# A change to a kernel

A Trainium2 kernel in raw Bass. Each change is traced through the code before it is run; then its result is given, and at the end why.

## The inputs

From the reference program:

~~~python
D_MODEL = 2048
BATCH = 1
SEQ = 512
DEPTH = 1
D_MIX = D_MODEL
N_MIXERS = 4
D_GROUP = D_MIX // N_MIXERS
HEAD_DIM = 128
N_HEADS = D_GROUP // HEAD_DIM
CHUNK = 128
CONV_WIDTH = 3
POOL_WINDOWS = (2, 4, 8, 16)
N_POOL = len(POOL_WINDOWS)
D_IN_PROJ = D_GROUP + 2 * D_GROUP + 3 * D_GROUP + D_GROUP
N_EXPERT_GROUPS = 4
EXPERTS_PER_GROUP = 8
N_EXPERTS = N_EXPERT_GROUPS * EXPERTS_PER_GROUP
TOP_K = 2
D_EXPERT = 768
MOE_BLOCK = 128
EPS = 1e-6
kernel_name = "hybrid_fourier_sgu_conv_pool_hmoe_encoder"
_drawn_inputs = setup_inputs
def setup_inputs(seed: int = 0) -> dict:
    key = jax.random.key(seed)
    ks = jax.random.split(key, 20)
    f32 = jnp.float32
    L = DEPTH
    def nrm(k, shape, scale):
        return jax.random.normal(k, shape, f32) * scale
    return {
        "x": nrm(ks[0], (BATCH, SEQ, D_MODEL), 1.0),
        "mix_norm": 1.0 + nrm(ks[1], (L, D_MODEL), 0.02),
        "w_in": nrm(ks[2], (L, D_MODEL, D_IN_PROJ), D_MODEL ** -0.5),
        "w_fourier": nrm(ks[3], (L, D_GROUP, D_GROUP), D_GROUP ** -0.5),
        "w_spatial": nrm(ks[4], (L, N_HEADS, CHUNK, CHUNK), CHUNK ** -0.5),
        "b_spatial": 1.0 + nrm(ks[5], (L, N_HEADS, CHUNK), 0.1),
        "conv_w": nrm(ks[6], (L, CONV_WIDTH, D_GROUP), CONV_WIDTH ** -0.5),
        "w_pool": nrm(ks[7], (L, N_POOL, HEAD_DIM, HEAD_DIM), HEAD_DIM ** -0.5),
        "pool_scale": 1.0 + nrm(ks[8], (L, D_GROUP), 0.1),
        "out_norm": 1.0 + nrm(ks[9], (L, N_MIXERS, D_GROUP), 0.02),
        "w_out": nrm(ks[10], (L, D_MIX, D_MODEL), D_MIX ** -0.5),
        "ffn_norm": 1.0 + nrm(ks[11], (L, D_MODEL), 0.02),
        "w_group": nrm(ks[12], (L, D_MODEL, N_EXPERT_GROUPS), D_MODEL ** -0.5),
        "b_group": nrm(ks[13], (L, N_EXPERT_GROUPS), 0.01),
        "w_router": nrm(ks[14], (L, D_MODEL, N_EXPERTS), D_MODEL ** -0.5),
        "b_router": nrm(ks[15], (L, N_EXPERTS), 0.01),
        "w_gate": nrm(ks[16], (L, N_EXPERTS, D_MODEL, D_EXPERT), D_MODEL ** -0.5),
        "w_up": nrm(ks[17], (L, N_EXPERTS, D_MODEL, D_EXPERT), D_MODEL ** -0.5),
        "w_down": nrm(ks[18], (L, N_EXPERTS, D_EXPERT, D_MODEL), D_EXPERT ** -0.5),
        "final_norm": 1.0 + nrm(ks[19], (D_MODEL,), 0.02),
    }
def setup_inputs(seed=0):
    import zlib
    import numpy as np
    out = dict(_drawn_inputs(seed))
    spreads = {}
    factors = {'ffn_norm': 2.684, 'b_group': 5.406, 'b_router': 6.74, 'final_norm': 2.912}
    for name, (base, spread) in spreads.items():
        noise = np.random.default_rng([zlib.crc32(name.encode()), seed]).standard_normal(out[name].shape)
        drawn = base * np.exp(spread * noise) if base else spread * noise
        out[name] = __import__('jax').numpy.asarray(drawn.astype(out[name].dtype))
    for name, factor in factors.items():
        out[name] = (out[name] * factor).astype(out[name].dtype)
    return out
~~~

## The kernel

This version passes the check below. Parts that the changes do not touch are left out, as marked.

~~~python
from contextlib import ExitStack
import concourse.bass as bass
import numpy as np
from concourse import mybir
F32 = mybir.dt.float32
F32R = mybir.dt.float32r
I32 = mybir.dt.int32
U32 = mybir.dt.uint32
ALU = mybir.AluOpType
ACT = mybir.ActivationFunctionType
AX = mybir.AxisListType
P = 128
# ... lines 13 to 26 left out
EG = 8
E = G * EG
DE = 768
HF = DE // 2
FT = DE // P
SLOTS = 64
NSPLIT = T // SLOTS - 1
OVER = 2 * T // SLOTS
NA = 2 * NT
BIG = 1e30
NOBODY = 512
FAR = 8192.0
UK = 4
NU = KT // UK
CHUNKS = (0, 2, 1, 6, 4, 5, 3)
GROUPS = (0, 1, 3, 2)
FOURIER, SPATIAL, POOLING, CONV = range(4)
IN_UNITS = NCH * NU
UNITS = IN_UNITS + NT * NU
RAW = 3
QK = KT // 2
DK = FT // 2
PARTS = 6
RING = 5
TILES = E * PARTS
PAIRS = E // 2
OVER_PAIRS = OVER // 2
FINAL = 768
HALF = D // 2
LAST = ((0, 0, 3), (0, 3, 6), (1, 0, 3), (1, 3, 5), (1, 5, 6))
SUMS = ((0, 0), (0, 1), (0, 2), (0, 3), (1, 0), (1, 1), (1, 2), (1, 3))
ADDS = ((0, 0), (0, 1), (0, 2), (0, 3), (1, 0), (1, 1), (1, 2), (1, 3))
# ... lines 59 to 64 stand in the diff
NCOL = C_CONV + 3 * NH
X_PIECES = ((0, 1), (1, 2), (2, 4), (4, 8), (8, 12), (12, 16))
def x_piece(k):
    return [first <= k < last for first, last in X_PIECES].index(True)
def stored(chunk):
    return NH * max(chunk - 1, min(chunk, 1))
def build(nc, x, w_in, w_fourier, b_spatial, w_pool, w_out, ffn_norm, w_group, b_group, w_router, b_router,
          w_gate, w_up, w_down, final_norm, x_turned, columns, spatial_turned, dft_seq, dft_head, edge_scale, out):
    ctx = ExitStack()
    with ctx:
        def sem(name):
            return ctx.enter_context(nc.semaphore(name))
        KB = 256
        R = 32 * KB
        with ExitStack() as first:
            _, split_h, split_w0, split_w1 = [first.enter_context(nc.sbuf_tensor(f"split_{name}", [P, R], F32R))
                                              for name in ("x", "h", "w0", "w1")]
        regions = [ctx.enter_context(nc.sbuf_tensor(f"region_{name}", [P, n], F32))
                   for name, n in (("x", R), ("h", R), ("w0", R), ("w1", R), ("rest", 53200 - 4 * R))]
        ps = ctx.enter_context(nc.psum_tensor("banks", [P, 8, 512], F32))
        x2_dram = nc.dram_tensor("x2_rows", (T, D), F32).ap()
        def at(off, *dims):
            n = int(np.prod(dims))
            r = min(off // R, 4)
            off -= r * R
            v = regions[r][:, off:off + n]
            if len(dims) == 2:
                v = v.rearrange("p (a b) -> p a b", a=dims[0])
            if len(dims) == 3:
                v = v.rearrange("p (a b c) -> p a b c", a=dims[0], b=dims[1])
            if len(dims) == 4:
                v = v.rearrange("p (a b c d) -> p a b c d", a=dims[0], b=dims[1], c=dims[2])
# ... lines 97 to 131 left out
        before = at(o, P); o += P
# ... lines 133 to 143 left out
        part = at(o, NT, 4); o += 4 * NT
# ... lines 145 to 153 left out
        slot = at(o, NT, 2); o += NA
# ... lines 155 to 171 left out
        back = [split_w0[:, o:o + T] for o in (16 * KB, 18 * KB)]
        final_row = at(W0 + 20 * KB, D)
        pick = split_w0[:, 28 * KB:32 * KB].rearrange("p (a b) -> p a b", a=NA)
        hTe = at(W1 + 24 * KB, KT, SLOTS)
        act = at(W1 + 28 * KB, HF)
        aT = at(W1 + 28 * KB + HF, HF // P, P)
        gained = at(RAWS, NT, FINAL)
        junk3 = [at(H + t * 4 * KB, HALF) for t in range(6)]
        junk4 = at(RAWS + 16 * KB, D)
        o = W1 + 24 * KB
        prod = at(o, NT, G, EG); o += NT * E
        both = at(o, 2, NT, E); o += NT * 2 * E
        lg_bias = at(o, NT, G + E); o += NT * (G + E)
        slot_far = at(o, 2, NT); o += NA
        full = at(o, 2, NT, E); o += 2 * NT * E
        A = at(o, NT, E); o += NT * E
        tot = at(o, NT, E); o += NT * E
        Q = at(o, NT, E); o += NT * E
        t1 = at(o, NT, E); o += NT * E
        les = at(o, NT, EG); o += NT * EG
        les2 = at(o, NT, EG); o += NT * EG
        r8 = at(o, NT, EG); o += NT * EG
        oh = at(o, 2, NT, EG); o += 2 * NT * EG
        ohg = at(o, NT, G); o += NT * G
        lgm = at(o, NT, G); o += NT * G
        r4 = at(o, NT, G); o += NT * G
        v4 = at(o, 12, NT); o += 12 * NT
        extra = at(o, E); o += E
        over_end = at(o, E); o += E
        over_v = at(o, E); o += E
        assert o <= Z, (o, Z)
# ... lines 203 to 210 stand in the diff
        def y_rows(y, b, c):
            g = b ^ c
            return y[c][g * SLOTS:(g + 1) * SLOTS, :].rearrange("p (a b) -> p a b", a=2)
        win_v = w_in[0].rearrange("(k p) n -> p k n", p=P)
        wout_v = w_out[0].rearrange("(k p) n -> p k n", p=P)
        x2_v = x2_dram.rearrange("(t p) n -> p t n", p=P)
        wg_v = w_gate[0].rearrange("e (p k) n -> e p k n", k=KT)
        wu_v = w_up[0].rearrange("e (p k) n -> e p k n", k=KT)
        wdn_v = w_down[0].rearrange("e (q p k) n -> e q p k n", q=2, p=P)
        x_v = x[0].rearrange("(t p) n -> p t n", p=P)
        xT_v = x_turned.rearrange("(k p) t -> p k t", p=P)
        out_v = out[0].rearrange("(t p) n -> p t n", p=P)
        xT_landed = [sem(f"xT_landed{j}") for j in range(len(X_PIECES))]
        raw0_landed, cols_landed = [sem(f"raw0_landed{j}") for j in range(2)], sem("cols_landed")
        early_landed = [sem(f"early_landed{t}") for t in range(NT)]
        x_back = [sem(f"x_back{t}") for t in range(NT)]
        head_landed, edges_landed, gain_landed = sem("head_landed"), sem("edges_landed"), sem("gain_landed")
        dft_landed, wf_landed, mixw_landed = sem("dft_landed"), sem("wf_landed"), sem("mixw_landed")
        router_landed = sem("router_landed")
        raw_landed = [sem(f"raw_landed{r}") for r in range(RAW)]
        final_landed = sem("final_landed")
        tile_landed = [sem(f"tile_landed{s}") for s in range(RING + 1)]
        last_landed = [sem(f"last_landed{k}") for k in range(len(LAST))]
        last_down, last_hi, last_lo = sem("last_down"), sem("last_hi"), sem("last_lo")
        last_sum, last_added, f_redone, f_pre = sem("last_sum"), sem("last_added"), sem("f_redone"), sem("f_pre")
        over_landed = [sem(f"over_landed{s}") for s in range(PARTS)]
        tile_used = sem("tile_used")
        consts = sem("consts")
        x_sq, x_rms, x_rinv = sem("x_sq"), sem("x_rms"), sem("x_rinv")
        rstd_ps, rstd_ready = sem("rstd_ps"), sem("rstd_ready")
        ht_hi, ht_lo = sem("ht_hi"), sem("ht_lo")
        w_hi_ready, w0_lo, w_ready, w_used = sem("w_hi_ready"), sem("w0_lo"), sem("w_ready"), sem("w_used")
# ... lines 243 to 264 left out
        hte_ps, hte_ready = sem("hte_ps"), sem("hte_ready")
        silu_ready, act_ready = sem("silu_ready"), sem("act_ready")
        at_ps, at_ready = sem("at_ps"), sem("at_ready")
        tokens_ready = sem("tokens_ready")
        m_hi_ready, m_lo_ready, back_ready = sem("m_hi_ready"), sem("m_lo_ready"), sem("back_ready")
        comb_ps, comb_added = sem("comb_ps"), sem("comb_added")
# ... lines 271 to 278 left out
        def _(sp):
            def raw_unit(u):
                c, q = divmod(u, NU)
# ... lines 282 to 292 left out
            def raw0_piece(part, landed):
                sp.dma_start(raw[0][:, part, :], win_v[:, part, 0:DG]).then_inc(landed, 16)
# ... lines 295 to 339 left out
            x_rows(2)
            raw_unit(33)
            raw_unit(34)
            x_rows(3)
            def weight(expert, part, slot, landed):
                if part < 4:
                    src = (wg_v, wu_v)[part // 2]
                    q = part % 2
                    sp.dma_start(ring_gu[slot], src[expert, :, q * QK:(q + 1) * QK, :]).then_inc(landed, 16)
                else:
                    sp.dma_start(ring_down[slot], wdn_v[expert, part - 4]).then_inc(landed, 16)
            def tile(n):
                s = slot_of(n)
                weight(*nth_tile(n), s, tile_landed[s])
            def save_columns(n):
                sp.wait_ge(x2_stored, NT * n + NT)
                sp.dma_start(x2_v[:, :, n * 512:(n + 1) * 512], x_sb[:, :, n * 512:(n + 1) * 512]).then_inc(x2_saved[0], 16)
            raw_unit(35)
            raw_unit(36)
            save_columns(0)
            for u in (37, 38):
                raw_unit(u)
            sp.wait_ge(y_normed, KT)
            tile(0)
            for u in (39, 40):
                raw_unit(u)
            save_columns(1)
            for u in range(41, UNITS):
                raw_unit(u)
            save_columns(2)
            sp.wait_ge(w_ready, UNITS)
            tile(1)
# ... lines 372 to 390 stand in the diff
                            q, k = first // DK, slice(first % DK, (last - 1) % DK + 1)
                            sp.dma_start(ring_last[slot_of(n)][:, first:last, :],
                                         wdn_v[E - 1, q, :, k, c * HALF:(c + 1) * HALF]).then_inc(last_landed[piece], 16)
                else:
                    tile(n)
                if n == 2 * RING + 1:
                    sp.wait_ge(over_ready, 1)
                    sp.dma_start(final_row, final_norm.rearrange("(a n) -> a n", a=1).to_broadcast([P, D]))\
                        .then_inc(final_landed, 16)
            n_over = sp.value_load(over_i[0:1, OVER:OVER + 1], min_val=0, max_val=OVER)
            with sp.If(n_over > 0):
                with sp.Fori(0, OVER_PAIRS) as j:
                    for b in (0, 1):
                        expert = sp.value_load(over_i[0:1, bass.ds(j * 2 + b, 1)], min_val=0, max_val=E - 1)
                        for part in range(PARTS):
                            done = j * (2 * PARTS) + (TILES + PARTS * b)
                            sp.wait_ge(tile_used, done if part < PARTS - 1 else done + 1)
                            weight(expert, part, part % RING, over_landed[part])
                sp.wait_ge(tile_used, TILES + OVER * PARTS)
            for t in range(NT):
                if t in (1, 2):
                    sp.wait_ge(out_ready, t + 1)
                    sp.wait_ge(out_rest_ready, t + 1)
                    sp.dma_start(out_v[:, t, :], x_sb[:, t, :]).then_inc(out_saved, 16)
                else:
                    sp.wait_ge(out_ready, t + 1)
                    sp.dma_start(out_v[:, t, FINAL:], x_sb[:, t, FINAL:]).then_inc(out_saved, 16)
                    sp.wait_ge(out_rest_ready, t + 1)
                    sp.dma_start(out_v[:, t, 0:FINAL], x_sb[:, t, 0:FINAL]).then_inc(out_saved, 16)
            sp.wait_ge(out_saved, 16 * (NT + 2))
        @block.gpsimd
        def _(pool):
# ... lines 423 to 467 left out
            for u in range(6, UNITS):
# ... lines 469 to 489 left out
            pool.wait_ge(w_used, UNITS)
# ... lines 491 to 494 left out
            for i in range(PAIRS):
                gather(i, first=(i == 0))
            n_over = pool.value_load(over_i[0:1, OVER:OVER + 1], min_val=0, max_val=OVER)
            with pool.If(n_over > 0):
                with pool.Fori(PAIRS, PAIRS + OVER_PAIRS) as i:
                    gather(i)
                pool.wait_ge(rows_gathered, 16 * (PAIRS + OVER_PAIRS))
                pool.wait_ge(comb_added, 4 * (E + OVER))
            pool.wait_ge(rows_gathered, 16 * PAIRS)
            pool.wait_ge(final_landed, 16)
            pool.wait_ge(tile_used, TILES - 4)
# ... lines 506 to 509 left out
        def _(ae):
# ... lines 511 to 532 left out
            for t in range(NT):
                if t < NT - 1:
                    ae.wait_ge(z_ps, 3 + t + 1)
                else:
                    ae.wait_ge(w_used, 2 * NU)
                a.activation(v_rows[:, t, :], ps[:, 4 + t, :], ACT.Gelu, scale=stat[:, 8 + t:9 + t]).then_inc(v_gelu, 1)
            def squares(nth, group, done, count):
                for m in range(NH):
                    ae.wait_ge(done, count + m + 1)
# ... lines 542 to 547 left out
            def split_high(nth):
                ae.wait_ge(w_used, IN_UNITS - NU + nth + 1)
                for m in range(NH):
                    ae.wait_ge(y_normed, NH * nth + m + 1)
                    a.activation(y_hi[:, NH * nth + m, :], yT[:, NH * GROUPS[nth] + m, :], ACT.Copy).then_inc(y_hi_split, 1)
# ... lines 553 to 574 left out
            def square_x2(n, t):
# ... lines 576 to 579 left out
                a.activation(junk2[j % 2], x_sb[:, t, n * 512:(n + 1) * 512], ACT.Square,
                             accum_out=part[:, t, n:n + 1]).then_inc(x2_sq, 1)
# ... lines 582 to 604 left out
            def store_high(e, i, b):
                ae.wait_ge(tile_used, e * PARTS + PARTS)
# ... lines 607 to 610 left out
            def silu(e, i, b, s, earlier=0):
                ae.wait_ge(tile_used, e * PARTS + (2 - earlier))
                ae.wait_ge(plan_read, i * 9 + 9)
                a.activation(act, ps[:, 0, 0:HF], ACT.Silu, scale=planned[:, s, 3 + 2 * b:4 + 2 * b]).then_inc(silu_ready, 1)
            for e in range(E):
                i, b = divmod(e, 2)
                silu(e, i, b, i % 2, 2 if e == E - 1 else 0)
                if b:
                    if i:
                        ae.wait_ge(comb_ps, i * 8)
                    if i < PAIRS - 1:
# ... lines 622 to 624 left out
            ae.wait_ge(tile_used, TILES - 2)
# ... lines 626 to 634 left out
            def square_first(t, done, count):
                a.activation(junk3[t], x_sb[:, t, 0:HALF], ACT.Square, accum_out=stat[:, 12 + t:13 + t]).then_inc(done, 1)
                ae.wait_ge(done, count)
                a.activation(stat[:, 16 + t:17 + t], stat[:, 12 + t:13 + t], ACT.Identity, bias=eps, scale=1.0 / D)\
                    .then_inc(done, 1)
                ae.wait_ge(done, count + 1)
# ... lines 641 to 647 left out
            with ae.If(n_over > 0):
                with ae.Fori(PAIRS, PAIRS + OVER_PAIRS) as i:
# ... lines 650 to 654 left out
                ae.wait_ge(comb_added, 4 * (E + OVER))
# ... lines 656 to 676 left out
            rms_last(2)
            scale_rest(1)
            rms_last(3)
            scale_rest(2)
            scale_rest(3)
        @block.tensor
        def _(pe):
            t_ = nc.tensor
            def w_in_step(u, kk, m):
                c, q = divmod(u, NU)
                k, s, cols_m = q * UK + kk, u % 2, slice(m * P, (m + 1) * P)
                if c == 1:
                    for h, w in ((h_hi, w_hi), (h_hi, w_lo), (h_lo, w_hi)):
                        mm = t_.matmul(ps[:, 4 + m, :], h[:, k, cols_m], w[s][:, kk, :],
                                       start=(k == 0 and w is w_hi and h is h_hi), stop=(k == KT - 1 and h is h_lo))
                    return mm
                for w, h in ((w_hi, h_hi), (w_hi, h_lo), (w_lo, h_hi)):
                    mm = t_.matmul(ps[:, 4 * (c % 2) + m, :], w[s][:, kk, cols_m], h[:, k, :],
                                   start=(k == 0 and w is w_hi and h is h_hi), stop=(k == KT - 1 and w is w_lo))
                return mm
            def w_in_unit(u):
                if u > 1:
                    pe.wait_ge(w_ready, u + 1)
                if u % NU < NU - 1:
                    for kk in range(UK):
                        if u == 1:
                            pe.wait_ge(w0_lo, UK + kk + 1)
                        if u < 3:
                            pe.wait_ge(ht_lo, 4 * u + kk + 1)
                        for m in range(4):
                            mm = w_in_step(u, kk, m)
                else:
# ... lines 709 to 715 stand in the diff
                        if m < 3:
                            mm.then_inc(z_ps, 1)
                mm.then_inc(w_used, 1)
            def w_in_pass(kk, w, h):
                for m in range(4):
                    mm = t_.matmul(ps[:, m, :], w[0][:, kk, m * P:(m + 1) * P], h[:, kk, :],
                                   start=(kk == 0 and w is w_hi and h is h_hi), stop=False)
                return mm
            def rstd_rows():
                pe.wait_ge(x_rinv, 1)
                pe.wait_ge(consts, 2)
                for t in range(NT):
                    mm = t_.matmul(ps[:, 7, t * P:(t + 1) * P], stat[:, 8 + t:9 + t].to_broadcast([P, P]), ident,
                                   start=True, stop=True)
                mm.then_inc(rstd_ps, 1)
            for kk in range(UK):
                pe.wait_ge(w_hi_ready, kk + 1)
                pe.wait_ge(ht_hi, kk + 1)
                w_in_pass(kk, w_hi, h_hi)
                pe.wait_ge(ht_lo, kk + 1)
                w_in_pass(kk, w_hi, h_lo)
                pe.wait_ge(w0_lo, kk + 1)
                mm = w_in_pass(kk, w_lo, h_hi)
            mm.then_inc(w_used, 1)
            for u in (1, 2, 3):
                w_in_unit(u)
            z_parity = z_four.rearrange("p h (a i r) -> p h a i r", a=2, r=2)
            def head_dft(s):
                if s >= 2:
                    pe.wait_ge(ab_stored, s - 1)
                for h in range(NH):
                    c = (h % 2) * 2 * HD
                    mm = t_.matmul(ps[:, 2 * (s % 2) + h // 2, c:c + 2 * HD], z_parity[:, h, s // 2, :, s % 2], dfth,
                                   start=True, stop=True)
                mm.then_inc(ab_ps, 1)
            def seq_dft(h, bank):
                for r in (0, 1):
                    half = ps[:, bank, r * (T // 2):(r + 1) * (T // 2)]
                    for c in (0, 1):
                        for a in (0, 1):
                            s = 2 * a + r
                            mm = t_.matmul(half, ab[:, s, h, c * HD:(c + 1) * HD], dft[:, c, s, :],
                                           start=(c == 0 and a == 0), stop=(c == 1 and a == 1))
                mm.then_inc(ft_ps, 1)
            def fourier_out(m):
                for k in range(NH):
                    mm = t_.matmul(ps[:, m, :], wf[:, k, m * P:(m + 1) * P], fT[:, k, :],
                                   start=(k == 0), stop=(k == NH - 1))
                mm.then_inc(yf_ps, 1)
            def mix(h):
                pe.wait_ge(yf_stored, h + 1)
                for n in range(NT):
                    mm = t_.matmul(ps[:, h, n * P:(n + 1) * P], v_rows[:, n, h * HD:(h + 1) * HD], wsT[:, h, :],
                                   start=True, stop=True)
                mm.then_inc(mix_ps, 1)
            def mean_square(nth, bank):
                if nth < CONV:
                    pe.wait_ge(sq_summed, 3 * nth + 3)
# ... lines 774 to 779 stand in the diff
            head_dft(0)
            head_dft(1)
            w_in_unit(5)
            head_dft(2)
            head_dft(3)
            w_in_unit(6)
            pe.wait_ge(dft_landed, 16)
            pe.wait_ge(ab_stored, NT)
            seq_dft(0, 0)
            seq_dft(1, 1)
            w_in_unit(7)
            pe.wait_ge(ft_stored, 2)
            w_in_unit(8)
            pe.wait_ge(v_gelu, NT)
            seq_dft(2, 4)
            seq_dft(3, 5)
            w_in_unit(9)
            w_in_unit(10)
            w_in_unit(11)
            pe.wait_ge(ft_stored, NH)
            w_in_unit(12)
            pe.wait_ge(z_stored, stored(3))
            pe.wait_ge(wf_landed, 16)
            fourier_out(0)
            fourier_out(1)
            w_in_unit(13)
            fourier_out(2)
            fourier_out(3)
            w_in_unit(14)
            pe.wait_ge(mixw_landed, 48)
            for h in range(NH):
                mix(h)
# ... lines 812 to 835 left out
            def out_step(u, kk, t):
                n, q = divmod(u - IN_UNITS, NU)
# ... lines 838 to 842 left out
            def out_unit(u):
                n, q = divmod(u - IN_UNITS, NU)
# ... lines 845 to 851 left out
                else:
                    if n == 0:
                        pe.wait_ge(y_lo_split, KT)
                    for t in range(NT):
                        for kk in range(UK):
                            mm = out_step(u, kk, t)
                        mm.then_inc(*((xo_ps, 1) if t < NT - 1 else (w_used, 1)))
# ... lines 859 to 863 left out
                mm.then_inc(w_used, 1)
# ... lines 865 to 927 left out
            def plan(i, first=False):
                if first:
                    pe.wait_ge(half_ready, 1)
                else:
                    pe.wait_ge(pick_ready, i + 1)
                for j in range(NA):
                    if first and j == NA // 2:
                        pe.wait_ge(pick_ready, 1)
                    mm = t_.matmul(ps[:, 5, 0:6], pick[:, j, :], asg_split[:, j // 2, j % 2, :],
                                   start=(j == 0), stop=(j == NA - 1))
                mm.then_inc(plan_ps, 1)
            def transpose_rows(i, b):
                pe.wait_ge(rows_gathered, i * 16 + 16)
                pe.sem_inc(turns, 1)
                r = slice(b * SLOTS, (b + 1) * SLOTS)
                by_k = hg[r, :].rearrange("p (c k) -> p k c", k=KT)
                for k in range(KT):
                    c = (k % 8) * SLOTS
                    mm = t_.transpose(ps[:, 2 + k // 8, c:c + SLOTS], by_k[:, k, :], ident[r, r])
                    if k % 8 == 7:
                        mm.then_inc(hte_ps, 1)
            def combine(i, t):
                if t == 0:
                    pe.wait_ge(back_ready, i * 2 + 2)
                for c in (0, 1):
                    if t == 0:
                        pe.wait_ge(m_lo_ready, i * 4 + (3 + c))
                    if t:
                        pe.wait_ge(comb_added, i * 8 + (2 * t - 1 + c))
                    for n in (0, 1):
                        for y in (m_hi, m_lo):
                            mm = t_.matmul(ps[:, 2 + 2 * c + n, :], back[c][:, t * P:(t + 1) * P],
                                           y[c][:, n * 512:(n + 1) * 512], start=(y is m_hi), stop=(y is m_lo))
                    mm.then_inc(comb_ps, 1)
            def sum_last(nth):
                c, t = SUMS[nth]
                if nth >= 3:
                    pe.wait_ge(last_added, added(*SUMS[nth - 3]))
                for n in (0, 1):
                    for y in (m_hi, m_lo):
                        mm = t_.matmul(ps[:, 2 + 2 * (nth % 3) + n, :], back[n][:, t * P:(t + 1) * P],
                                       y[n][:, c * 512:(c + 1) * 512], start=(y is m_hi), stop=(y is m_lo))
# ... lines 970 to 976 stand in the diff
                                j = 2 * c + n
                                mm = t_.matmul(ps[n * SLOTS:(n + 1) * SLOTS, 6 + c, :], aT[:, kk, q * SLOTS:(q + 1) * SLOTS],
                                               ring_down[slot][:, kk, j * 512:(j + 1) * 512],
                                               start=(q == 0 and kk == 0), stop=(q == 1 and kk == DK - 1))
                    mm.then_inc(tile_used, 1)
            def down_last(pieces):
                for piece in pieces:
                    c, first, last = LAST[piece]
                    pe.wait_ge(last_landed[piece], 16)
                    for k in range(first, last):
                        q, kk = divmod(k, DK)
                        for n in (0, 1):
                            g = 1 ^ n
                            mm = t_.matmul(ps[g * SLOTS:(g + 1) * SLOTS, c, :], aT_last[:, kk, q * SLOTS:(q + 1) * SLOTS],
                                           ring_last[slot_of(TILES - 2 + c)][:, k, n * 512:(n + 1) * 512],
                                           start=(k == 0), stop=(k == 2 * DK - 1))
                    if last == 2 * DK:
                        mm.then_inc(last_down, 1)
            def last_pair_end():
                pe.wait_ge(at_ready, E)
                down_last((0, 1, 2))
                pe.wait_ge(m_lo_ready, 4 * PAIRS)
                pe.wait_ge(back_ready, 2 * PAIRS)
                pe.wait_ge(last_lo, 2)
                sum_last(0)
                sum_last(1)
                down_last((3,))
                sum_last(2)
                down_last((4,))
                sum_last(3)
                pe.wait_ge(last_lo, 4)
                for nth in range(4, 8):
                    sum_last(nth)
            def gate_up(part, slot):
                u, q = divmod(part, 2)
                for kk in range(QK):
                    k = q * QK + kk
                    for h in (0, 1):
                        mm = t_.matmul(ps[h * SLOTS:(h + 1) * SLOTS, u, 0:HF], hTe[:, k, :],
                                       ring_gu[slot][:, kk, h * HF:(h + 1) * HF],
                                       start=(k == 0), stop=(k == KT - 1))
                mm.then_inc(tile_used, 1)
            def transpose_act(e):
                pe.wait_ge(act_ready, e + 1)
                by_row = act.rearrange("p (c j) -> p j c", j=DK)
                for j in range(DK):
                    mm = t_.transpose(ps[:, 4, j * P:(j + 1) * P], by_row[:, j, :], ident)
                mm.then_inc(at_ps, 1)
            def down(b, part, slot):
                q = part - 4
                for kk in range(DK):
                    for n in (0, 1):
                        for c in (0, 1):
                            g = b ^ c
                            mm = t_.matmul(ps[g * SLOTS:(g + 1) * SLOTS, 6 + n, :], aT[:, kk, q * SLOTS:(q + 1) * SLOTS],
# ... lines 1032 to 1071 stand in the diff
            n_over = pe.value_load(over_i[0:1, OVER:OVER + 1], min_val=0, max_val=OVER)
            with pe.If(n_over > 0):
                pe.wait_ge(comb_added, 8 * PAIRS)
                pe.wait_ge(f_pre, 4)
                pe.sem_inc(comb_ps, 8)
                pe.sem_inc(tile_used, 2)
                with pe.Fori(PAIRS, PAIRS + OVER_PAIRS) as i:
                    pe.wait_ge(comb_added, i * 8)
                    plan(i)
                    for b in (0, 1):
                        transpose_rows(i, b)
                        pe.wait_ge(hte_ready, i * 4 + (2 * b + 2))
                        for part in range(PARTS):
                            if part == 4:
                                transpose_act(i * 2 + b)
                                pe.wait_ge(at_ready, i * 2 + (b + 1))
                                pe.wait_ge(m_lo_ready, i * 4 + 2 * b)
                            pe.wait_ge(over_landed[part], i * 32 + (16 * (b + 1) - 32 * PAIRS))
                            if part < 4:
                                gate_up(part, part % RING)
                            else:
                                down(b, part, part % RING)
                    pe.wait_ge(plan_read, i * 9 + 9)
                    for t in range(NT):
                        combine(i, t)
                pe.wait_ge(comb_added, 4 * (E + OVER))
            pe.wait_ge(last_added, 2 * NT)
        @block.vector
        def _(ve):
            v = nc.vector
            done = 0
            def then(ins):
# ... lines 1104 to 1109 left out
                ve.wait_ge(xT_landed[x_piece(k)], 16)
                ve.wait_ge(ht_hi, k + 1)
                v.scalar_tensor_tensor(h_lo[:, k, :], xT[:, k, :], cols[:, C_MIX + k:C_MIX + k + 1],
                                       h_hi[:, k, :].bitcast(F32), ALU.mult, ALU.subtract).then_inc(ht_lo, 1)
            def split_high(u):
                ve.wait_ge(raw_landed[u % RAW], 16 * (u // RAW + 1))
                if u >= 2:
                    ve.wait_ge(w_used, u - 1)
                v.tensor_copy(w_hi[u % 2], raw[u % RAW]).then_inc(w_hi_ready, 1)
            def chunk_done(c, m):
                if m < 3:
                    ve.wait_ge(z_ps, 3 * c + m + 1)
                else:
                    ve.wait_ge(w_used, NU * (c + 1))
            def store_z(c):
                for m in range(NH):
                    chunk_done(c, m)
                    v.tensor_tensor(zT[c][:, m, :], ps[:, 4 * (c % 2) + m, :], rstd_x, ALU.mult).then_inc(z_stored, 1)
            for kk in range(UK):
                ve.wait_ge(raw_landed[0] if kk >= 2 else raw0_landed[kk], 16)
                v.tensor_copy(w_hi[0][:, kk, :], raw[0][:, kk, :]).then_inc(w_hi_ready, 1)
                low_h(kk)
            low_h(4)
            split_high(1)
            low_h(5)
            low_h(6)
            low_h(7)
            split_high(2)
            for k in range(8, 12):
                low_h(k)
            split_high(3)
            for k in range(12, 16):
# ... lines 1142 to 1150 stand in the diff
            def store_ab(s):
                ve.wait_ge(ab_ps, s + 1)
                bank = 2 * (s % 2)
                v.tensor_copy(ab[:, s].rearrange("p (a b) c -> p a (b c)", a=2), ps[:, bank:bank + 2, :])\
                    .then_inc(ab_stored, 1)
            def store_ft(h):
                ve.wait_ge(ft_ps, h + 1)
                bank = (0, 1, 4, 5)[h]
                v.tensor_copy(fT[:, h, T // 2:], ps[:, bank, T // 2:]).then_inc(ft_odd, 1)
                ve.wait_ge(ft_odd, h + 1)
                v.tensor_tensor(fT[:, h, 0:T // 2], ps[:, bank, 0:T // 2], fT[:, h, T // 2:], ALU.add).then_inc(ft_even, 1)
                ve.wait_ge(ft_even, h + 1)
                v.tensor_tensor(fT[:, h, T // 2:], ps[:, bank, 0:T // 2], fT[:, h, T // 2:], ALU.subtract)\
                    .then_inc(ft_stored, 1)
            split_high(6)
            store_ab(0)
            store_ab(1)
            split_high(7)
            store_ab(2)
            store_ab(3)
            split_high(8)
            store_ft(0)
            store_ft(1)
            split_high(9)
            store_ft(2)
            store_ft(3)
            split_high(10)
            split_high(11)
            split_high(12)
            store_z(2)
            split_high(13)
            split_high(14)
# ... lines 1183 to 1283 left out
            def add_x(n, t):
                if t < NT - 1:
                    ve.wait_ge(xo_ps, 3 * n + t + 1)
                else:
                    ve.wait_ge(w_used, IN_UNITS + NU * (n + 1))
                tile = x_sb[:, t, n * 512:(n + 1) * 512]
                v.tensor_tensor(tile, ps[:, 4 * ((n + 1) % 2) + t, :], tile, ALU.add).then_inc(x2_stored, 1)
            def add_logits(n):
# ... lines 1292 to 1295 left out
                elif n == 0:
# ... lines 1297 to 1300 left out
            for n in range(NT):
# ... lines 1302 to 1317 left out
                if u + 4 < UNITS:
                    split_high(u + 4)
            ve.wait_ge(x2_sq, 4 * NT)
            v.tensor_reduce(stat[:, 12:16], part, AX.X, ALU.add).then_inc(x2_rms, 1)
# ... lines 1322 to 1383 left out
            then(v.tensor_reduce(slot.rearrange("p a k -> p k a"), both, AX.X, ALU.add))
            def compare(first, last, ready, order=0):
                n = last - first
                v.tensor_tensor(pick[:, first:last], row_slot[order].rearrange("p (a b) -> p a b", a=1).to_broadcast([P, n, P]),
                                slot.rearrange("p a (b c) -> p (a b) c", c=1)[:, first:last].to_broadcast([P, n, P]),
                                ALU.is_equal).then_inc(ready, 1)
            def next_compare(i, order=0):
                ve.wait_ge(plan_ps, i)
                v.tensor_scalar(slot, slot, -float(2 * SLOTS), None, ALU.add).then_inc(slots_shifted, 1)
# ... lines 1393 to 1412 left out
            def add_rows(i, t):
                for c in (0, 1):
                    ve.wait_ge(comb_ps, i * 8 + (2 * t + c + 1))
                    tile = x_sb[:, t, c * 1024:(c + 1) * 1024].rearrange("p (a b) -> p a b", a=2)
                    v.tensor_tensor(tile, ps[:, 2 + 2 * c:4 + 2 * c, :], tile, ALU.add).then_inc(comb_added, 1)
            def store_low(e, b):
                for c in (0, 1):
                    g = b ^ c
                    ve.wait_ge(m_hi_ready, e * 2 + (c + 1))
                    v.tensor_tensor(y_rows(m_lo, b, c), ps[g * SLOTS:(g + 1) * SLOTS, 6:8, :],
                                    y_rows(m_hi, b, c).bitcast(F32), ALU.subtract).then_inc(m_lo_ready, 1)
            def activate(e, i, b, s, earlier=0):
                ve.wait_ge(tile_used, e * PARTS + (4 - earlier))
# ... lines 1426 to 1429 left out
            def store_rows_T(e):
                for half in (0, 1):
                    ve.wait_ge(hte_ps, e * 2 + (half + 1))
                    k = slice(half * 8, half * 8 + 8)
                    v.tensor_tensor(hTe[:, k, :], ps[:, 2 + half, :].rearrange("p (b c) -> p b c", c=SLOTS),
                                    gain_pk[:, k].rearrange("p (b c) -> p b c", c=1).to_broadcast([P, 8, SLOTS]),
                                    ALU.mult).then_inc(hte_ready, 1)
            def store_at(e, turned=aT):
                ve.wait_ge(at_ps, e + 1)
                v.tensor_copy(turned.rearrange("p a b -> p (a b)"), ps[:, 4, 0:HF]).then_inc(at_ready, 1)
# ... lines 1440 to 1454 left out
            then(v.tensor_tensor(slot, slot, slot_far.rearrange("p k a -> p a k"), ALU.add))
# ... lines 1456 to 1464 left out
            for i in range(PAIRS):
                for b in (0, 1):
# ... lines 1467 to 1470 left out
                    if b:
                        if i == 0:
                            ve.wait_ge(tile_used, PARTS)
# ... lines 1474 to 1477 left out
                    if not b and i + 1 < PAIRS:
# ... lines 1479 to 1484 left out
                    if not b and i + 2 < PAIRS:
# ... lines 1486 to 1490 left out
            for n in (0, 1):
                for c in (0, 1):
                    ve.wait_ge(m_hi_ready, 4 * (PAIRS - 1) + (2 * n + c + 1))
                    v.tensor_tensor(last_rows(m_lo, 0, n, c), ps[n * SLOTS:(n + 1) * SLOTS, 6 + c, :],
                                    last_rows(m_hi, 0, n, c).bitcast(F32), ALU.subtract).then_inc(m_lo_ready, 1)
# ... lines 1496 to 1514 left out
            with ve.If(n_over > 0):
                ve.wait_ge(last_added, 2 * NT)
                ve.sem_inc(comb_added, 8)
                with ve.Fori(PAIRS, PAIRS + OVER_PAIRS) as i:
# ... lines 1519 to 1529 left out
                ve.wait_ge(comb_added, 4 * (E + OVER))
# ... lines 1531 to 1578 left out
~~~

## The check

Each version is built for the chip and then run in the instruction-level simulator with its race detector on. The run must end, and the outputs must be finite and agree with the reference within bounds. A version can fail by a data race, a semaphore race, a deadlock, NaN or inf, wrong values, a read of memory that it has not written, or a refusal by the build. The simulator fills memory that was never written with NaN and refuses most reads of bytes that still belong to an earlier tile.

## Change 1, to the kernel above

~~~diff
--- before.py
+++ after.py
@@ -59,6 +59,16 @@
 TAIL = tuple((E - 2 + b, part) for b in (0, 1) for part in range(4)) + tuple((E - 2 + b, part) for b in (0, 1) for part in (4, 5))
 def added(c, t):
     return ADDS.index((c, t)) + 1
+FIRST_SLOTS = (0, 1, 2, 3, 4, 5, 0, 1, 2, 3, 4, 0)
+SLOTS_OF_PAIR = (1, 2, 3, 4, 1, 2, 0, 3, 1, 2, 4, 0)
+def slot_of(n):
+    i, j = divmod(n, 2 * PARTS)
+    return SLOTS_OF_PAIR[j] if i else FIRST_SLOTS[j]
+def held_by(n):
+    return max(m for m in range(n) if slot_of(m) == slot_of(n))
+def nth_use(i, j):
+    s = SLOTS_OF_PAIR[j]
+    return (i - 1) * SLOTS_OF_PAIR.count(s) + (FIRST_SLOTS.count(s) + SLOTS_OF_PAIR[:j + 1].count(s))
 def nth_tile(n):
     return divmod(n, PARTS) if n < TILES - 2 * PARTS else TAIL[n - (TILES - 2 * PARTS)]
 C_MIX, C_OUT, C_FFN, C_SCALE, C_CONV = 0, KT, 2 * KT, 3 * KT, 3 * KT + NH
@@ -203,8 +213,6 @@
         split_cmp = at(W0 + 24 * KB, E, NSPLIT)
         id_cmp = at(W0 + 26 * KB, OVER, E)
         zero32 = at(W0 + 25 * KB, E)
-        def slot_of(n):
-            return n if n <= RING else (n - RING - 1) % RING
         def last_rows(y, b, n, c):
             g = b ^ n
             return y[n][g * SLOTS:(g + 1) * SLOTS, c * 512:(c + 1) * 512]
@@ -372,19 +380,20 @@
             def save_last(t):
                 sp.wait_ge(x2_stored, 3 * NT + t + 1)
                 sp.dma_start(x2_v[:, t, 3 * 512:], x_sb[:, t, 3 * 512:]).then_inc(x2_saved[1], 16)
+            sp.wait_ge(w_used, UNITS - 1)
+            tile(2)
+            tile(3)
             for t in range(NT - 1):
                 save_last(t)
             sp.wait_ge(w_used, UNITS)
-            tile(2)
             save_last(NT - 1)
-            tile(3)
             tile(5)
             sp.wait_ge(logits_ps, 4 * NT)
             sp.wait_ge(x2_sq, 4 * NT)
             sp.wait_ge(rows_gathered, 16)
             tile(4)
             for n in range(RING + 1, TILES):
-                sp.wait_ge(tile_used, n - RING if n <= 2 * RING else n - RING + 1)
+                sp.wait_ge(tile_used, held_by(n) + 1)
                 if n >= TILES - 2:
                     for piece, (c, first, last) in enumerate(LAST):
                         if c == n - (TILES - 2):
@@ -709,7 +718,7 @@
                     if u == 3:
                         pe.wait_ge(ht_lo, KT)
                     for m in range(4):
-                        if u == 3 and m == 3:
+                        if u == 3 and m == 1:
                             rstd_rows()
                         for kk in range(UK):
                             mm = w_in_step(u, kk, m)
@@ -774,6 +783,7 @@
                 else:
                     pe.wait_ge(conv_summed, 3)
                 t_.matmul(ps[:, bank, :], mean_w, sq[nth][:, 0, :], start=True, stop=True).then_inc(ms_ps, 1)
+            pe.wait_ge(rstd_ready, 1)
             w_in_unit(4)
             pe.wait_ge(z_stored, NH)
             pe.wait_ge(head_landed, 16)
@@ -970,7 +980,7 @@
                 mm.then_inc(last_sum, 1)
             def down_early():
                 for q in (0, 1):
-                    slot = landed(TILES - 4 + q)
+                    slot = landed(PAIRS - 1, 2 * PARTS - 4 + q)
                     for kk in range(DK):
                         for c in (0, 1):
                             for n in (0, 1):
@@ -1032,40 +1042,59 @@
                                            ring_down[slot][:, kk, (2 * c + n) * 512:(2 * c + n + 1) * 512],
                                            start=(q == 0 and kk == 0), stop=(q == 1 and kk == DK - 1))
                 mm.then_inc(tile_used, 1)
-            def landed(n):
-                s = slot_of(n)
-                pe.wait_ge(tile_landed[s], 16 if n <= RING else 16 * ((n - 1) // RING + 1))
+            def landed(i, j):
+                s = SLOTS_OF_PAIR[j]
+                pe.wait_ge(tile_landed[s], 16 * nth_use(i, j))
+                return s
+            def landed_first(j):
+                s = FIRST_SLOTS[j]
+                pe.wait_ge(tile_landed[s], 16 * FIRST_SLOTS[:j + 1].count(s))
                 return s
             plan(0, True)
             pe.wait_ge(plan_read, 9)
             transpose_rows(0, 0)
-            for e in range(E):
-                i, b = divmod(e, 2)
-                n = e * PARTS if e < E - 1 else TILES - 8
-                if e == E - 1:
-                    pe.wait_ge(at_ready, e)
+            for b in (0, 1):
                 for part in range(4):
                     if part < 2:
-                        pe.wait_ge(hte_ready, 2 * e + part + 1)
-                    gate_up(part, landed(n + part))
-                    if i and part in ((0, 1) if b else (1, 2)):
-                        pe.wait_ge(hte_ready, 2 * e + 2)
+                        pe.wait_ge(hte_ready, 2 * b + part + 1)
+                    gate_up(part, landed_first(PARTS * b + part))
+                if not b:
+                    plan(1)
+                transpose_rows(b, 1 - b)
+                transpose_act(b)
+                pe.wait_ge(at_ready, b + 1)
+                if b:
+                    pe.wait_ge(m_lo_ready, 2)
+                for part in (4, 5):
+                    down(b, part, landed_first(PARTS * b + part))
+            def gates_up(i, b, j):
+                for part in range(4):
+                    if part < 2:
+                        pe.wait_ge(hte_ready, i * 4 + (2 * b + part + 1))
+                    gate_up(part, landed(i, j + part))
+                    if part in ((0, 1) if b else (1, 2)):
+                        pe.wait_ge(hte_ready, i * 4 + (2 * b + 2))
                         combine(i - 1, 2 * b + (part if b else part - 1))
-                if i:
-                    pe.wait_ge(comb_added, 8 * (i - 1) + 4 * b + 4)
-                if not b:
-                    if i + 1 < PAIRS:
+                pe.wait_ge(comb_added, (i - 1) * 8 + (4 * b + 4))
+            with nc.Fori(1, PAIRS - 1, engines=[pe.engine], hint_back_edge=True) as i:
+                for b in (0, 1):
+                    gates_up(i, b, PARTS * b)
+                    if not b:
                         plan(i + 1)
-                    transpose_rows(i, 1)
-                elif i + 1 < PAIRS:
-                    transpose_rows(i + 1, 0)
-                transpose_act(e)
-                if e < E - 2:
-                    pe.wait_ge(at_ready, e + 1)
-                    if e:
-                        pe.wait_ge(m_lo_ready, 2 * e)
+                        transpose_rows(i, 1)
+                    else:
+                        transpose_rows(i + 1, 0)
+                    transpose_act(i * 2 + b)
+                    pe.wait_ge(at_ready, i * 2 + (b + 1))
+                    pe.wait_ge(m_lo_ready, i * 4 + 2 * b)
                     for part in (4, 5):
-                        down(b, part, landed(n + part))
+                        down(b, part, landed(i, PARTS * b + part))
+            gates_up(PAIRS - 1, 0, 0)
+            transpose_rows(PAIRS - 1, 1)
+            transpose_act(E - 2)
+            pe.wait_ge(at_ready, E - 1)
+            gates_up(PAIRS - 1, 1, 4)
+            transpose_act(E - 1)
             pe.wait_ge(m_lo_ready, 2 * (E - 2))
             down_early()
             last_pair_end()
@@ -1142,9 +1171,9 @@
                 low_h(k)
             ve.wait_ge(x_rms, 1)
             v.reciprocal(stat[:, 8:12], stat[:, 4:8]).then_inc(x_rinv, 1)
+            split_high(4)
             ve.wait_ge(rstd_ps, 1)
             v.tensor_copy(rstd_x, ps[:, 7, :]).then_inc(rstd_ready, 1)
-            split_high(4)
             ve.wait_ge(rstd_ready, 1)
             store_z(0)
             split_high(5)
~~~

### Trace

1. Hunks in order.
 - Constants: adds `FIRST_SLOTS`, `SLOTS_OF_PAIR`, `slot_of`, `held_by`, `nth_use`; the old `slot_of` (`(n - 6) % 5` past tile 5) goes.
 - SP queue: `tile(2)` and `tile(3)` move up behind `w_used >= UNITS - 1`; the ring wait becomes `held_by(n) + 1`.
 - PE: `rstd_rows()` goes from m == 3 to m == 1 of unit 3 (PSUM bank 7), and a `rstd_ready` wait precedes unit 4.
 - PE: `down_early` and `landed` use pair positions; the expert loop is split into a first pair, a `Fori(1, 15)` and a last pair.
 - Vector: `split_high(4)` moves before the `rstd_ps` wait.

2. Slot map. E = 32 and PARTS = 6 give TILES = 192. Tiles 0 to 11 sit in 0,1,2,3,4,5,0,1,2,3,4,0, the same as before. Pair 1 is 12→1, 13→2, 14→3, 15→4, 16→1, 17→2, 18→0, 19→3, 20→1, 21→2, 22→4, 23→0. The last pair is 180→1, 181→2, 182→3, 183→4, 184→1, 185→2, 186→0, 187→3, 188→1, 189→2, 190→4, 191→0. The old map gave 186→0, 187→1, 188→2, 189→3, 190→4, 191→0. The `ring_last` slots (4 and 0) are therefore unchanged; 187, 188 and 189 move.

3. Can a load overwrite a live tile or wait for ever? n = 11 has `held_by` 6, so it waits for 7, as before. n = 18 waits for 12, n = 22 for 16, n = 24 for 21, n = 188 for 185. Each waits for an earlier tile only, and PE consumes in tile order, so neither an overwrite between tiles nor a cycle arises.

4. Landing counts. Slot 1, i = 1, j = 0: `nth_use` = 0 + 2 + 1 = 3, and the tiles in slot 1 are 1, 7, 12. Slot 0, j = 6: 3 + 1 = 4, with tiles 0, 6, 11, 18. For i = 15, j = 8: 14·3 + 2 + 3 = 47, which is tile 188. Positions 10 and 11 of the last pair use `last_landed`. The counts agree.

5. PE loop. The first pair: gate tiles 0–3, `plan(1)`, `transpose_rows(0, 1)`, downs 4, 5; then gates 6–9, `transpose_rows(1, 0)`, `m_lo_ready >= 2`, downs 10, 11. This is the old order at e = 0, 1. Trip i = 7: `hte_ready` 29, 30 for b = 0, `combine(6, 0)` and `(6, 1)`, `comb_added >= 52`, `plan(8)`; it matches 8(i − 1) + 4. At i = 14 `plan(15)` is the last plan. The last pair keeps `at_ready >= 31` before the gates of expert 31, and `down_early` reads positions 8 and 9, tiles 188 and 189. Order and waits are kept.

6. `rstd_rows` in bank 7. Unit 3 is chunk 0 in banks 0–3, so writing bank 7 early meets nothing of that chunk. Unit 4 is chunk 1 and starts in banks 4–7. Formerly `w_ready` for unit 4 followed the vector copy of bank 7; with `split_high(4)` moved earlier that order is lost. The added `pe.wait_ge(rstd_ready, 1)` restores it. `split_high(4)` waits for `w_used >= 3`, which units 0 to 2 give before `rstd_rows`, and `x_rinv` is issued before it, so there is no cycle.

7. Early `tile(2)`, `tile(3)`. At `w_used >= 43` only unit 43 (k 12 to 15) is left. The slot addresses are in left-out lines. If they are the first 24 KB of 32 KB regions, with the split y halves laid out by k, unit 43 reads only the last 8 KB and the early loads are free. `junk3` at H spanning 6 · 4 KB and `hTe` at W1 + 24 KB fit that. No failure follows from the printed lines.

8. Who else uses ring memory and counts on the old map? The pool engine keeps `pool.wait_ge(tile_used, TILES - 4)`, that is 188, after `final_landed`. It cannot be for `final_row` (W0 + 20 KB), which has its own semaphore. What does 188 release? Under the old map tiles 188–191 were in 2, 3, 4, 0, so 188 released exactly slot 1, whose last tile was 187. Under the new map slot 1 holds tile 188, which counts only at 189.

9. Is something written in slot 1 then? `gained = at(RAWS, NT, FINAL)` takes 4 · 768 floats, 12 KB from RAWS, and `junk4` takes RAWS + 16 KB to + 24 KB. A gate tile is 8 · 768 floats = 24 KB, the same as RAW = 3 raw units of 4 · 512 floats (8 KB each). `tile(1)` is issued only after `sp.wait_ge(w_ready, UNITS)`, the moment the last raw unit has been read, so slot 1 is the RAWS area. A product with `final_row` prepared there by the pool would fit. The body of that block (506–509) and the ring addresses are left out; this identification rests on the sizes and the waits.

10. Order of the two sides. PE's last gate raises `tile_used` to 188. PE then runs `transpose_act(E - 1)`, waits `m_lo_ready >= 60`, and reads slot 1 as `ring_down` in `down_early`, raising 189 after it. The pool may start writing at 188. Nothing printed makes the pool wait for 189. The DMA that fills tile 188 was released at 185 and is likewise not ordered before the pool write by a count of 188. The Trainium skill's overview says the engines run in parallel and are ordered only by semaphores, so both pairs are open.

11. ACT's `tile_used >= TILES - 2` (190) covers tiles 188 and 189, so `junk3` and anything in slots 1, 2 and 3 is safe behind it. Only the pool threshold of 188 is stale.

12. Forecast: counts, deadlock freedom and bank 7 hold. The remap moves the last use of slot 1 from tile 187 to tile 188 while the pool still waits for 188, so its writes at RAWS meet the DMA and PE accesses of tile 188 unordered. A data race is expected; wrong values would come second.

Verdict before the run: it fails with a data race (chance of passing: 17 in 100).

### Result

The version passed the check. It also gave the right result on a Trainium2 chip.

## Why change 1 passed

A near version failed with a data race:

~~~text
PsumBankConflict: PSUM bank conflict (core 0): PE WRITE(banks) and the earlier DVE READ(banks) both use PSUM bank 7, partitions 0-31, and nothing orders them: the earlier instruction is DVE instruction #26 and engine PE is only synchronized with DVE instructions through #25.
Prior Instruction I-5469 : DVE TensorCopy wait:S[rstd_ps]>=1 out=[dt.float32@region_rest_set+19200:[[20432, 128], [1, 512]]] in=[dt.float32@banks_set+3584:[[4096, 128], [1, 512]]]  update:S[rstd_ready]++1
[cut]
~~~

From that version to this one:

~~~diff
--- before.py
+++ after.py
@@ -719,5 +719,5 @@
                         pe.wait_ge(ht_lo, KT)
                     for m in range(4):
-                        if u == 3 and m == 3:
+                        if u == 3 and m == 1:
                             rstd_rows()
                         for kk in range(UK):
@@ -784,4 +784,5 @@
                     pe.wait_ge(conv_summed, 3)
                 t_.matmul(ps[:, bank, :], mean_w, sq[nth][:, 0, :], start=True, stop=True).then_inc(ms_ps, 1)
+            pe.wait_ge(rstd_ready, 1)
             w_in_unit(4)
             pe.wait_ge(z_stored, NH)
~~~

The near version broke at PSUM bank 7. `rstd_rows()` has PE write `ps[:, 7, ...]`, and the vector engine copies it out with `v.tensor_copy(rstd_x, ps[:, 7, :])`. Unit 4 is chunk 1, whose matmuls go to `ps[:, 4 + m, :]`, so m = 3 writes bank 7 again.

Before the change the copy stood ahead of `split_high(4)`. Unit 4's `pe.wait_ge(w_ready, u + 1)` then likely covered the copy; the lines that raise `w_ready` are left out. The change puts `split_high(4)` first, so that wait no longer does. `z_stored` is awaited only after unit 4.

`pe.wait_ge(rstd_ready, 1)`, placed before `w_in_unit(4)`, restores the order, since the copy itself raises `rstd_ready`.

The near version lacked that wait. Counting the vector instructions from `v.tensor_copy(w_hi[0]...)` gives 23 through `low_h(15)`, then the reciprocal 24, `split_high(4)` 25 and the copy 26. The message says the same: DVE #26 is the bank 7 copy, and PE is synchronized only through #25. The message does not name the PE write, but the code leaves only unit 4's: it is the next PE write to bank 7 after `rstd_rows()`, and the `z_stored` wait right after unit 4 follows the copy. The rule is the message's: PE and DVE on one bank need an order. The PSUM page gives the chip's rule, per bank and quadrant. Moving `rstd_rows()` to m == 1 orders nothing here.

The chip run also gave the right result.

The trace in hindsight. The inference of steps 8 to 10 went wrong, though their slot numbers and counts are right. From `pool.wait_ge(tile_used, TILES - 4)` they concluded that the pool engine writes `gained = at(RAWS, NT, FINAL)` over ring slot 1. Two links were assumed: that slot 1 lies at RAWS, inferred from equal 24 KB sizes and `sp.wait_ge(w_ready, UNITS)`, and that the pool writes `gained` behind that wait with nothing further to order it. No printed line states either, and the clean run rules out at least their combination. Which link is false is not shown. Step 9 admitted that the identification rested on inference, yet step 12 made it the forecast; the printed code supported only an open question. The last sentence of step 11, that the pool threshold is stale, rests on the same inference.

For the last pair, step 2 compares the old map only from tile 186 on and names only 187, 188 and 189 as moving, which is incomplete. By the old `(n - RING - 1) % RING`, tiles 180 to 185 sat in 4, 0, 1, 2, 3, 4, and now sit in 1, 2, 3, 4, 1, 2. They move too.

Step 6 had the real risk and its closing line right. The landing counts of step 4 recount correctly.

To carry over. When a vector instruction is moved ahead of a PSUM read, check whether a PE wait covered that read only through their old order, and look for a direct wait on the read before PE's next write to the bank. A buffer overlap inferred only from sizes and wait counts does not establish a race.
